# A change to a kernel

A Trainium2 kernel in raw Bass. Each change is traced through the code before it is run; then its result is given, and at the end why.

## The inputs

From the reference program:

~~~python
D_MODEL = 1024
BATCH = 1
SEQ = 256
DEPTH = 2
RMS_EPS = 1e-6
Q_BLOCK = 128
NEG_INF = -1e30
T5_BUCKETS = 32
T5_MAX_EXACT = T5_BUCKETS // 2
T5_MAX_DISTANCE = 1024
DIFF_HEADS = 4
DIFF_HEAD_DIM = 64
DIFF_QK_WIDTH = DIFF_HEADS * 2 * DIFF_HEAD_DIM
DIFF_V_WIDTH = DIFF_HEADS * 2 * DIFF_HEAD_DIM
MOBA_HEADS = 4
MOBA_HEAD_DIM = 128
MOBA_BLOCK = 256
MOBA_TOPK = 3
MOBA_Q_CHUNK = 32
MOBA_WIDTH = MOBA_HEADS * MOBA_HEAD_DIM
MLA_HEADS = 8
MLA_Q_RANK = 256
MLA_KV_RANK = 128
MLA_NOPE_DIM = 64
MLA_ROPE_DIM = 32
MLA_V_DIM = 64
MLA_WIDTH = MLA_HEADS * MLA_V_DIM
ROPE_THETA = 10000.0
N_BRANCH = 3
BRANCH_WIDTH = 512
N_BIAS_HEADS = DIFF_HEADS + MOBA_HEADS
D_FF = 4 * D_MODEL
IN_SPLITS = (DIFF_QK_WIDTH, DIFF_QK_WIDTH, DIFF_V_WIDTH,
             MOBA_WIDTH, MOBA_WIDTH, MOBA_WIDTH,
             MLA_Q_RANK, MLA_KV_RANK, MLA_ROPE_DIM,
             N_BRANCH * D_MODEL)
IN_OFFSETS = tuple(sum(IN_SPLITS[:i + 1]) for i in range(len(IN_SPLITS) - 1))
def setup_inputs(seed=0):
    out = dict(first_inputs(seed))
    for name, value in second_inputs(seed + 1).items():
        if name != "x":
            out[name + "_2"] = value
    return out
def setup_inputs(seed=0):
    import zlib
    import numpy as np
    out = dict(_drawn_inputs(seed))
    spreads = {}
    factors = {'mla_q_norm': 6.193,
     'mla_kv_norm': 3.008,
     'dn_a_log_2': 5.673,
     'dn_norm_2': 64.0,
     'rk_w2_2': 8.0,
     'rk_a0_2': 4.594,
     'rk_k_k_2': 24.247,
     'rk_k_a_2': 9.051,
     'rk_ln_w_2': 64.0,
     'rk_ln_b_2': 64.0,
     'hy_conv_b_2': 8.0,
     'hy_ffn_b1_2': 7.375,
     'hy_ffn_b2_2': 5.408,
     'hy_ffn_b3_2': 5.146,
     'hy_ffn_freq_2': 8.0,
     'hy_deltas_2': 5.603,
     'ple_norm_2': 4.477,
     'ln_g_2': 4.058,
     'ln_b_2': 3.922}
    for name, (base, spread) in spreads.items():
        noise = np.random.default_rng([zlib.crc32(name.encode()), seed]).standard_normal(out[name].shape)
        drawn = base * np.exp(spread * noise) if base else spread * noise
        out[name] = jnp.asarray(drawn.astype(out[name].dtype))
    for name, factor in factors.items():
        out[name] = (out[name] * factor).astype(out[name].dtype)
    return out
~~~

## The kernel

This version passes the check below. Parts that the changes do not touch are left out, as marked.

~~~python
import math
import numpy as np
import concourse.bass as bass
from concourse import mybir
from concourse.alu_op_type import AluOpType as ALU
FP32 = mybir.dt.float32
FP32R = mybir.dt.float32r
INT32 = mybir.dt.int32
ACT = mybir.ActivationFunctionType
AX = mybir.AxisListType
P = 128
S = 256
TT = S // P
D = 1024
KT = D // P
# ... lines 16 to 44 left out
HY_ORDER, HY_SHORT, HY_EMB, HY_F = 2, 3, 33, 64
# ... lines 46 to 52 left out
def const_tables():
# ... lines 54 to 94 left out
    ang = 2.0 * np.pi * ((t * f) % (2 * S)) / (2 * S)
    alt = np.where(np.arange(S) % 2 == 0, 1.0, -1.0)
    tiles = lambda m: m.reshape(TT, P, -1).transpose(1, 0, 2).reshape(P, -1)
    re, im = np.cos(ang), -np.sin(ang)
# ... lines 99 to 113 left out
    fb = np.linspace(1e-4, 15, 16, dtype=f32)[None, :]
    an = (f32(2.0 * math.pi / S) * np.arange(S, dtype=f32)[:, None] * fb).astype(f32)
    feats = np.zeros((P, S))
# ... lines 117 to 134 left out
def split(ap, *dims):
    if len(dims) == 1:
        return ap
    names = "abcde"[:len(dims)]
    return ap.rearrange(f"p ({' '.join(names)}) -> p {' '.join(names)}", **dict(zip(names, dims)))
# ... lines 140 to 147 left out
    def same(self, *event):
        if event:
            assert event not in self.counts.made, event
            self.counts.made[event] = (self.name, self.n)
# ... lines 152 to 154 left out
        self.engine, self.passed = engine, {}
    def wait_ge(self, *events):
        for event in events:
            name, value = (self.name, self.n) if event is self else self.counts.value(event)
            if value > self.passed.get(name, 0):
                self.passed[name] = value
                self.engine.wait_ge(self.counts.signals[name].sem, value)
# ... lines 162 to 168 left out
    def bank(self, use):
        return self.first.banks[use] if self.first else 0
class Kernel:
    def __init__(self, nc, dram, table_at, table_words, counts):
        self.nc, self.dram, self.table_at, self.counts = nc, dram, table_at, counts
        self.T = Engine(counts, nc, "tensor_done", nc.tensor)
        self.V = Engine(counts, nc, "vector_done", nc.vector)
        self.A = Engine(counts, nc, "scalar_done", nc.scalar)
        self.G = Engine(counts, nc, "gpsimd_done", nc.gpsimd)
        self.SP = Engine(counts, nc, "sync_done", nc.sync)
        self.slot_loaded = [Signal(counts, nc, f"slot{j}_loaded", 16) for j in range(RAW_SLOTS)]
        self.x_loaded, self.skew_loaded, self.cols_loaded, self.small_loaded, self.rows_loaded, self.scratch_stored, self.out_stored = [
            Signal(counts, nc, name, 16) for name in ("x_loaded", "skew_loaded", "cols_loaded", "small_loaded", "rows_loaded",
                                                      "scratch_stored", "out_stored")]
# ... lines 183 to 191 left out
        self.cut = [self.take_parts(f"weights{j}", PIECE) for j in range(CUT_SLOTS)]
        self.tables_at = self.top
        self.tables = self.take(table_words)
        self.pieces, self.piece = [], {}
# ... lines 196 to 213 left out
    def table(self, name):
        at, n = self.table_at[name]
        return self.tables[:, at:at + n]
    def claim(self, *use, bank=None):
        if bank is None:
            bank = self.turn % self.ring
            self.turn += 1
        if self.bank_use[bank] is not None:
            self.T.wait_ge(("free", *self.bank_use[bank]))
        self.bank_use[bank] = use
        self.counts.banks[use] = bank
        return self.banks[bank]
    def bank(self, *use):
        return self.banks[self.counts.bank(use)]
# ... lines 228 to 243 left out
    def load_piece(self):
        p, nc, SP = self.loaded, self.nc, self.SP
        self.loaded += 1
        dims, src = self.pieces[p]
        if p >= RAW_SLOTS:
            SP.wait_ge(("low", p - RAW_SLOTS))
# ... lines 250 to 255 left out
    def high_of_next(self):
        p, nc, A = self.cut_high, self.nc, self.A
# ... lines 258 to 264 left out
        for j, (lo, hi) in enumerate(self.halves(p)):
            nc.scalar.activation(high[:, lo:hi], self.raw[p % RAW_SLOTS][:, lo:hi], ACT.Copy).then_inc(*A("high", p, j))
    def low_of_next(self):
        p, nc, V = self.cut_low, self.nc, self.V
# ... lines 269 to 272 left out
        for j, (lo, hi) in enumerate(self.halves(p)):
# ... lines 274 to 287 left out
    def pair(self, use, piece, xT, *ready, kt=KT, bank=None):
        T = self.T
        b = self.claim(*use, bank=bank)
        T.wait_ge(*ready)
        p, w = self.weights(piece, kt, S)
        for j in range(2):
            for kk in range(kt):
                ins = self.product(b[:, j * S:(j + 1) * S], [part[:, kk, j * P:(j + 1) * P] for part in w],
                                   [part[:, kk, :] for part in xT], kk == 0, kk == kt - 1)
        ins.then_inc(*T(*use))
        T.same("used", p)
    def token_major(self, use, pieces, xT, n, *ready):
        T = self.T
# ... lines 301 to 319 left out
        nc, T = self.nc, self.T
# ... lines 321 to 326 left out
                    ins = nc.tensor.transpose(b[:, j * P:(j + 1) * P], src[:, t, (g + j) * P:(g + j + 1) * P], self.table("ident"))
                ins.then_inc(*T(*use, t, g))
    def turn_scalar(self, use, dst, tiles):
        nc, A = self.nc, self.A
        for t in range(TT):
            for g in range(0, tiles, 4):
                n = min(4, tiles - g)
                A.wait_ge((*use, t, g))
                nc.scalar.activation(dst[0][:, g:g + n, t * P:(t + 1) * P], split(self.bank(*use, t, g), 4, P)[:, 0:n, :],
                                     ACT.Copy).then_inc(*A("high", *use, t, g))
    def turn_vector(self, use, dst, tiles):
        nc, V = self.nc, self.V
# ... lines 339 to 347 left out
        nc, V = self.nc, self.V
# ... lines 349 to 353 left out
        nc, A = self.nc, self.A
        A.wait_ge(("variance", *tag))
        nc.scalar.activation(out, out, ACT.Sqrt).then_inc(*A("deviation", *tag))
    def wrapped_vector(self, tag, angle, turns, work, quarter, *ready):
        nc, V = self.nc, self.V
        magic = 1.5 * 2.0 ** 23
        V.wait_ge(*ready)
        nc.vector.tensor_scalar(turns, angle, 1.0 / (2.0 * math.pi), 0.25 * quarter, ALU.mult, ALU.add).then_inc(*V())
        for m in (magic, -magic):
            V.wait_ge(V)
            nc.vector.tensor_scalar(turns, turns, m, None, ALU.add).then_inc(*V())
        c1, c2 = 6.28125, 0.0019350051879882812
        src = angle
        for c in (c1, c2, 2.0 * math.pi - c1 - c2):
            V.wait_ge(V)
            nc.vector.scalar_tensor_tensor(work, turns, -c, src, ALU.mult, ALU.add).then_inc(*V())
            src = work
        if quarter:
            V.wait_ge(V)
            nc.vector.tensor_scalar(work, work, 0.5 * math.pi * quarter, None, ALU.add).then_inc(*V())
        V.wait_ge(V)
        nc.vector.tensor_scalar(work, work, PI_IN, -PI_IN, ALU.min, ALU.max).then_inc(*V("wrapped", *tag))
    def sine_scalar(self, tag, out, work):
        nc, A = self.nc, self.A
        A.wait_ge(("wrapped", *tag))
        nc.scalar.activation(out, work, ACT.Sin).then_inc(*A("sine", *tag))
# ... lines 380 to 398 left out
        self.hT = k.take_parts("hT", KT, S)
# ... lines 400 to 466 left out
def first_sync(k, f):
    nc, SP, dram = k.nc, k.SP, k.dram
# ... lines 469 to 471 left out
    SP.wait_ge(("rel_ones",))
    nc.sync.dma_start(f.diff_v[0:BUCKETS, 0, 0:N_BIAS], dram["rel_bias"]).then_inc(*small())
    nc.sync.dma_start(f.diff_v[:, 1, 0:TT].bitcast(INT32), dram["positions"]).then_inc(*small("positions_loaded"))
    SP.wait_ge(("rel_copied",))
    diag = dram["diagonals"]
    nc.sync.dma_start(diag[:, 0:REL_W], f.moba_v[0:N_BIAS, 0, 0:REL_W]).then_inc(*k.scratch_stored("diagonals_stored"))
    SP.wait_ge(("diagonals_stored",))
# ... lines 479 to 485 left out
    for l in range(DEPTH):
        broadcast = lambda name: dram[name][l:l + 1, :].partition_broadcast(P)[:, 0, :]
        if l:
            SP.wait_ge(("layer_done", l - 1))
# ... lines 490 to 495 left out
        SP.wait_ge(("weighed", "mix", l, 1, 1), ("headsT", l, 2, 3))
# ... lines 497 to 500 left out
    nc, T, table = k.nc, k.T, k.table
# ... lines 502 to 518 left out
def projections_tensor(k, f, l):
    nc, T = k.nc, k.T
    k.turn_tensor(("normed", "mix", l), split(f.flat_junk, TT, D), KT, [[("normed_by", "mix", l, t)] for t in range(TT)])
    h_ready = ("cut", "normed", "mix", l)
# ... lines 523 to 533 left out
            ins = nc.tensor.transpose(b[:, t * P:(t + 1) * P], f.low[:, t, j * P:(j + 1) * P], k.table("ident"))
# ... lines 535 to 568 left out
            ins = nc.tensor.transpose(b[:, j * S + t * P:j * S + (t + 1) * P], rot[:, t, j * P:(j + 1) * P], k.table("ident"))
# ... lines 570 to 573 left out
        ins = nc.tensor.transpose(b[:, t * P:(t + 1) * P], f.kr[:, t, :], k.table("ident"))
    ins.then_inc(*T("krT", l))
def gate_tensor(k, f, l, n):
    T = k.T
# ... lines 578 to 581 left out
        ins = k.product(b[:, m * S:(m + 1) * S], [part[:, kk, m * P:(m + 1) * P] for part in w],
                        [part[:, kk, :] for part in f.hT], kk == 0, kk == KT - 1)
# ... lines 584 to 589 left out
    T = k.T
# ... lines 591 to 608 left out
    nc, T, table = k.nc, k.T, k.table
# ... lines 610 to 627 left out
            ins = nc.tensor.transpose(b[:, j * P:(j + 1) * P], s[:, j * P:(j + 1) * P], table("ident"))
# ... lines 629 to 643 left out
                    ins = nc.tensor.transpose(b[:, t * P:(t + 1) * P], f.heads_out[:, t, j * P:(j + 1) * P], table("ident"))
# ... lines 645 to 666 left out
    nc, T = k.nc, k.T
# ... lines 668 to 687 left out
def first_vector(k, f):
    nc, V, table = k.nc, k.V, k.table
# ... lines 690 to 695 left out
    turns, work = f.moba_v[:, 1, 128:160], f.moba_v[:, 1, 160:192]
# ... lines 697 to 715 left out
    nc, V, x = k.nc, k.V, f.x
# ... lines 717 to 727 left out
    nc, V = k.nc, k.V
# ... lines 729 to 735 left out
    nc, V, stats, x = k.nc, k.V, f.stats, f.x
# ... lines 737 to 743 left out
def projections_vector(k, f, l):
    nc, V, stats = k.nc, k.V, f.stats
# ... lines 746 to 785 left out
    V.wait_ge(V, ("sine", "cos"))
# ... lines 787 to 797 left out
    work = f.junk[:, 1, 0:128]
    V.wait_ge(("cols_loaded", l))
    nc.vector.tensor_tensor(work.rearrange("p (a b) -> p a b", a=2), lam[:, 0::2, :], lam[:, 1::2, :], ALU.mult).then_inc(*V())
    V.wait_ge(V)
    nc.vector.tensor_reduce(stats[:, 16:18], split(work, 2, 64), AX.X, ALU.add).then_inc(*V("lambda_sums", l))
# ... lines 803 to 810 left out
    nc, V = k.nc, k.V
# ... lines 812 to 829 left out
    nc, V = k.nc, k.V
# ... lines 831 to 844 left out
    nc, V, stats = k.nc, k.V, f.stats
# ... lines 846 to 931 left out
    nc, V = k.nc, k.V
# ... lines 933 to 946 left out
def first_scalar(k, f):
    nc, A = k.nc, k.A
    k.high_of_next()
    for h in range(N_BIAS):
        A.wait_ge(("bias", h))
        nc.scalar.activation(f.bias[:, h, :], k.bank("bias", h)[:, 0:SCORE_W], ACT.Copy).then_inc(*A("free", "bias", h))
    work = f.moba_v[:, 1, 160:192]
# ... lines 954 to 966 left out
    nc, A = k.nc, k.A
# ... lines 968 to 973 left out
    nc, A = k.nc, k.A
# ... lines 975 to 979 left out
def projections_scalar(k, f, l):
    nc, A, stats = k.nc, k.A, f.stats
    normed_scalar(k, f, ("mix", l), *([("x_loaded",)] if l == 0 else [("layer_done", l - 1)]))
    for n in range(6):
        if n in (2, 5):
# ... lines 985 to 987 left out
            nc.scalar.activation((f.diff_v if n == 2 else f.moba_v)[:, 1, :], k.bank("v", l, n, 1), ACT.Copy).then_inc(*A("free", "v", l, n, 1))
        else:
            k.high_of_next()
            A.wait_ge(("qk", l, n, 0))
            nc.scalar.activation(f.qkT[:, n - n // 3, 0:2, :], split(k.bank("qk", l, n, 0), 2, S), ACT.Copy).then_inc(*A("free", "qk", l, n, 0))
# ... lines 993 to 996 left out
    nc.scalar.activation(f.low[:, 1, :], k.bank("low", l, 1)[:, 0:LOW], ACT.Copy).then_inc(*A("free", "low", l, 1))
# ... lines 998 to 1013 left out
    for m0 in (0, 2):
        A.wait_ge(("kn", l, m0))
        nc.scalar.activation(f.knT[:, m0:m0 + 2, :], split(k.bank("kn", l, m0), 2, S), ACT.Copy).then_inc(*A("free", "kn", l, m0))
    for t in range(TT):
        A.wait_ge(("mla_v", l, t))
        nc.scalar.activation(f.mla_v[:, t, :], k.bank("mla_v", l, t), ACT.Copy).then_inc(*A("free", "mla_v", l, t))
# ... lines 1020 to 1023 left out
    nc, A = k.nc, k.A
# ... lines 1025 to 1036 left out
def branch_scalar(k, f, l, g, half):
    nc, A = k.nc, k.A
    k.high_of_next()
    yield
    for m0 in (0, 2):
        tile = 4 * half + m0
        if g == N_BRANCH - 1:
            A.wait_ge(("added", l, g, tile))
            nc.scalar.activation(f.hT[0][:, tile:tile + 2, :], f.mixT[:, tile:tile + 2, :], ACT.Copy).then_inc(*A("high", "mix", l, tile))
        yield
def attention_scalar(k, f, l):
    nc, A = k.nc, k.A
# ... lines 1049 to 1055 left out
    def weighted(job):
# ... lines 1057 to 1060 left out
        nc.scalar.activation(f.probsT[job % 2], k.bank("turned", l, job)[:, 0:SCORE_W], ACT.Copy).then_inc(*A("free", "turned", l, job))
# ... lines 1062 to 1086 left out
def mlp_scalar(k, f, l):
    nc, A = k.nc, k.A
    for i in range(TURNS):
        for j in range(2):
# ... lines 1091 to 1099 left out
            nc.scalar.activation(f.hidden[j][0], f.u[j], ACT.Copy).then_inc(*A("high", "hidden", l, i, j))
# ... lines 1101 to 1112 left out
def gate_gpsimd(k, f, l, n):
    nc, G = k.nc, k.G
    G.wait_ge(("free", "gate", l, n))
    nc.gpsimd.tensor_scalar(f.gates[n], f.gates[n], 0.5, 0.5, ALU.mult, ALU.add).then_inc(*G("gate_made", l, n))
def branch_gpsimd(k, f, l, g, half):
    nc, G = k.nc, k.G
    if g == 0:
        return
    for m0 in (0, 2):
        tile = 4 * half + m0
        gate, mix = f.gates[4 * g + tile // 2], f.mixT[:, tile:tile + 2, :]
        G.wait_ge(("free", "branch", l, g, half, m0), G)
        nc.gpsimd.tensor_tensor(mix, mix, gate, ALU.add).then_inc(*G("added", l, g, tile))
# ... lines 1126 to 1129 left out
        self.x, self.mixed, self.hT = x, mixed, hT
# ... lines 1131 to 1144 left out
def close_sync(k, i, c):
    nc, SP, dram = k.nc, k.SP, k.dram
    SP.wait_ge(*[("mixer_done", i, e) for e in "TVAG"])
# ... lines 1148 to 1161 left out
    nc, V, stats, x = k.nc, k.V, c.stats, c.x
# ... lines 1163 to 1178 left out
        cut = slice(half * WB, (half + 1) * WB)
# ... lines 1180 to 1201 left out
        cut = slice(half * WB, (half + 1) * WB)
# ... lines 1203 to 1210 left out
def close_scalar(k, i, c):
    nc, A, stats = k.nc, k.A, c.stats
    A.wait_ge(("close_rows", i))
    nc.scalar.activation(c.pT[0], c.pT_in, ACT.Copy).then_inc(*A("high", "pT", i))
    for half in range(2):
        cut = slice(half * WB, (half + 1) * WB)
        k.high_of_next()
        for t in range(TT):
# ... lines 1219 to 1222 left out
            nc.scalar.activation(c.e[:, t, cut], b, ACT.Copy).then_inc(*A("free", "ple", i, half, t))
# ... lines 1224 to 1236 left out
        cut = slice(half * WB, (half + 1) * WB)
# ... lines 1238 to 1248 left out
        self.hT = k.take_parts("hT_even", KT, S)
# ... lines 1250 to 1258 left out
        self.U, self.work, self.rhs = take(WB), take(WB), take(WB)
# ... lines 1260 to 1310 left out
def even_sync(k, e):
    nc, SP, dram, small = k.nc, k.SP, k.dram, k.small_loaded
    SP.wait_ge(("layer_done", DEPTH - 1))
# ... lines 1314 to 1337 left out
    T = k.T
# ... lines 1339 to 1350 left out
    T = k.T
# ... lines 1352 to 1364 left out
    nc, T = k.nc, k.T
# ... lines 1366 to 1368 left out
        ins = nc.tensor.matmul(b[:, h * P:(h + 1) * P], left(h), right(h), start=True, stop=True)
    ins.then_inc(*T(*use))
def four_transposes(k, use, src, *ready):
    nc, T = k.nc, k.T
# ... lines 1373 to 1375 left out
        ins = nc.tensor.transpose(b[:, h * P:(h + 1) * P], src(h), k.table("ident"))
    ins.then_inc(*T(*use))
def l2_tensor(k, e, tag, squares, sel, fill):
    nc, T = k.nc, k.T
# ... lines 1380 to 1392 left out
    for t in range(TT):
        b = k.claim("l2_rows", *tag, t)
        T.wait_ge(("l2_scale", *tag))
        for j in range(4):
            for q in range(n):
                at = (t * 4 + j) * n + q
                ins = nc.tensor.matmul(b[q * rows:(q + 1) * rows, j * P:(j + 1) * P], sums[:, at:at + 1].to_broadcast([P, rows]),
                                       k.table("ident"), start=True, stop=True)
# ... lines 1401 to 1418 left out
def solve_tensor(k, e, tag, inv, which, rhs, U, work, width, fill, *ready):
    nc, T = k.nc, k.T
    for j, (mats, right, wait) in enumerate(((e.XT, rhs, ready), (e.masked, U, [("solved", *tag, 0)]), (e.XT, work, [("solved", *tag, 1)]))):
        b = k.claim("solve", *tag, j)
        T.wait_ge(("inverse", *inv), *wait)
        for i, u in enumerate(which):
# ... lines 1425 to 1427 left out
def even_tensor(k, e):
    nc, T, table = k.nc, k.T, k.table
    k.turn_tensor(("even_xT",), e.x, KT, [[("layer_done", DEPTH - 1)]] * TT)
    h_ready = ("cut", "even_xT")
    for part in range(3):
        for m0 in (0, 2):
            k.pair(("conv", part, m0), ("conv", part, m0), e.hT, h_ready)
    k.ring = 6
    fill = Filler(silu_tensor(k, e, "dn"), shifted_tensor(k, e), silu_tensor(k, e, "rk"))
    k.token_major(("ab",), [(("ab",), KT)], e.hT, DN_AB, h_ready)
# ... lines 1438 to 1449 left out
def delta_tensor(k, e, d, fill):
    nc, T, table = k.nc, k.T, k.table
# ... lines 1452 to 1461 left out
    for c in range(TT):
        cut = slice(c * P, (c + 1) * P)
        for right, name in ((0, "AT"), (1, "NT")):
            four_tensor(k, (name, d, c), lambda h: e.qkvT[:, 1, h, cut], lambda h: e.qkvT[:, right, h, cut], ("l2_done", "k"))
        four_tensor(k, ("beta", d, c), lambda h: beta[:, c, h:h + 1].to_broadcast([P, P]), lambda h: table("ident"))
# ... lines 1467 to 1469 left out
    rhs4, U4, work4 = (split(a, 4, P) for a in (e.rhs, e.U, e.work))
# ... lines 1471 to 1473 left out
        cut, tag = slice(c * P, (c + 1) * P), ("dn", d, step)
# ... lines 1475 to 1486 left out
    nc, T, table = k.nc, k.T, k.table
# ... lines 1488 to 1515 left out
def rwkv_step_tensor(k, e, d, step):
    nc, T, table = k.nc, k.T, k.table
    no_fill = lambda n=1: None
    c = step if d == 0 else TT - 1 - step
    cut, tag = slice(c * P, (c + 1) * P), ("rk", d, step)
    for h in range(RK_HEADS):
        hr = slice(64 * (h % 2), 64 * (h % 2) + 64)
        b = k.claim("M", *tag, h)
        T.wait_ge(("decayed", d))
        for j, left in enumerate((e.dbT, e.dkT)):
            ins = nc.tensor.matmul(b[:, j * 2 * P:(j + 1) * 2 * P], left[hr, h // 2, cut], e.arT[hr, h // 2, :, cut],
# ... lines 1527 to 1529 left out
    def pair_sums(use, terms, through_state, *ready):
        b = k.claim(*use)
        T.wait_ge(*ready)
        for m in range(RK_PAIRS):
# ... lines 1534 to 1536 left out
            for h in (2 * m, 2 * m + 1):
                for j, (which, right) in enumerate(terms):
# ... lines 1539 to 1545 left out
    solve_tensor(k, e, tag, tag, range(8), heads(e.rhs), heads(e.U), heads(e.work), 64, no_fill, ("rhs", *tag))
    pair_sums(("o", *tag), [(1, e.U), (3, e.v_tok[:, c, :])], 1, ("solved", *tag, 2))
    if step == 0:
# ... lines 1549 to 1552 left out
        for m in range(RK_PAIRS):
            ms = slice(m * P, (m + 1) * P)
            nc.tensor.matmul(b[:, ms], e.db_tok[:, ms], e.U[:, ms], start=True, stop=False)
# ... lines 1556 to 1563 left out
    nc, V = k.nc, k.V
# ... lines 1565 to 1582 left out
    nc, V = k.nc, k.V
# ... lines 1584 to 1597 left out
        cut = slice(t * P, (t + 1) * P)
# ... lines 1599 to 1603 left out
    nc, V = k.nc, k.V
# ... lines 1605 to 1608 left out
def invert_vector(k, e, tag, NT, d, fill, *ready):
    nc, V = k.nc, k.V
    X, XT, masked = e.X, e.XT, e.masked
    level = lambda i: k.table(f"level{d}_{i}").unsqueeze(1).to_broadcast([P, 8, P])
    ident8 = k.table("ident").unsqueeze(1).to_broadcast([P, 8, P])
# ... lines 1614 to 1629 left out
                nc.vector.tensor_tensor(part, part, split(k.bank(use, *tag, i, g), 4, P), ALU.subtract).then_inc(*V("free", use, *tag, i, g))
                V.same(name, *tag, i + 1, g)
    nc.vector.tensor_tensor(masked, NT, level(LEVELS - 1), ALU.mult).then_inc(*V("inverse", *tag))
def solve_vector(k, tag, U, n, width, fill):
    nc, V = k.nc, k.V
# ... lines 1635 to 1637 left out
    nc.vector.tensor_tensor(U, U, split(k.bank("solve", *tag, 2)[:, 0:n * width], n, width), ALU.subtract).then_inc(*V("solved", *tag, 2))
    V.same("free", "solve", *tag, 2)
    fill()
def even_vector(k, e):
    nc, V, table = k.nc, k.V, k.table
# ... lines 1643 to 1647 left out
    k.turn_vector(("even_xT",), e.hT, KT)
    for part in range(3):
        for m0 in (0, 2):
            k.low_of_next()
            r = e.raw[m0 // 2]
            V.wait_ge(("free", "conv", part, m0), ("even_loaded",))
# ... lines 1654 to 1698 left out
    nc, V = k.nc, k.V
# ... lines 1700 to 1728 left out
def delta_vector(k, e, d, fill):
    nc, V, table = k.nc, k.V, k.table
# ... lines 1731 to 1753 left out
            nc.vector.tensor_tensor(dst[:, us], split(k.bank(name, d, c), 4, P), decay[:, us], ALU.mult).then_inc(*V("free", name, d, c))
# ... lines 1755 to 1761 left out
    rhs4, U4, work4 = (split(a, 4, P) for a in (e.rhs, e.U, e.work))
    for step in range(TT):
# ... lines 1764 to 1790 left out
        else:
# ... lines 1792 to 1794 left out
            nc.vector.tensor_tensor(o, o, e.work, ALU.add).then_inc(*V())
def rwkv_vector(k, e):
    nc, V, table = k.nc, k.V, k.table
# ... lines 1798 to 1820 left out
    for t in range(TT):
        o = e.o_rk[:, t, :]
        o8, w8 = split(o, 8, 64), split(e.work, 8, 64)
# ... lines 1824 to 1832 left out
        nc.vector.tensor_tensor(e.work, o, o, ALU.mult).then_inc(*V())
# ... lines 1834 to 1844 left out
        nc.vector.tensor_tensor(o, o, e.work, ALU.add).then_inc(*V())
# ... lines 1846 to 1848 left out
    nc, V, table = k.nc, k.V, k.table
# ... lines 1850 to 1857 left out
    upto, before = split(flat(tmp), 8, P), split(flat(cur), 8, P)
# ... lines 1859 to 1879 left out
def rwkv_step_vector(k, e, d, step):
    nc, V, table = k.nc, k.V, k.table
# ... lines 1882 to 1893 left out
    solve_vector(k, tag, split(e.U, 8, 64), 8, 64, no_fill)
# ... lines 1895 to 1897 left out
        ins = nc.vector.tensor_copy(o, k.bank("o", *tag))
    else:
        ins = nc.vector.tensor_tensor(o, o, k.bank("o", *tag), ALU.add)
# ... lines 1901 to 1910 left out
    nc, A = k.nc, k.A
# ... lines 1912 to 1918 left out
def shifted_scalar(k, e):
    nc, A = k.nc, k.A
    for n in range(7):
# ... lines 1922 to 1925 left out
        nc.scalar.activation(e.raw[n % 2][:, :, 2:2 + S], split(k.bank("shifted", n), 2, S), ACT.Copy).then_inc(*A("free", "shifted", n))
        yield
def l2_scalar(k, e, tag, n, fill):
    nc, A = k.nc, k.A
# ... lines 1930 to 1935 left out
def tokens_scalar(k, tag, dst, fill):
    nc, A = k.nc, k.A
    A.wait_ge(("tokens", *tag, 1))
    nc.scalar.activation(dst[:, 1, :], k.bank("tokens", *tag, 1), ACT.Copy).then_inc(*A("free", "tokens", *tag, 1))
    A.same("tokens_done", *tag, 1)
    fill()
def invert_scalar(k, e, tag, fill):
    nc, A = k.nc, k.A
    fill()
    fill()
    for i in range(LEVELS - 2):
        for g in range(2):
            A.wait_ge(("nx", *tag, i, g))
            nc.scalar.activation(e.NX[:, 4 * g:4 * g + 4], split(k.bank("nx", *tag, i, g), 4, P), ACT.Copy).then_inc(*A("free", "nx", *tag, i, g))
def solve_scalar(k, tag, U, work, n, width, fill):
    nc, A = k.nc, k.A
    for j, dst in ((0, U), (1, work)):
        A.wait_ge(("solve", *tag, j))
        nc.scalar.activation(dst, split(k.bank("solve", *tag, j)[:, 0:n * width], n, width), ACT.Copy).then_inc(*A("solved", *tag, j))
# ... lines 1955 to 1957 left out
def even_scalar(k, e):
    nc, A, table = k.nc, k.A, k.table
    A.wait_ge(("layer_done", DEPTH - 1))
    k.turn_scalar(("even_xT",), e.hT, KT)
    for part in range(3):
        for m0 in (0, 2):
            k.high_of_next()
            A.wait_ge(("conv", part, m0), ("conv_done", part - 1, m0) if part else ("raw_zeroed", 0))
            nc.scalar.activation(e.raw[m0 // 2][:, :, 2:2 + S], split(k.bank("conv", part, m0), 2, S), ACT.Copy
                                 ).then_inc(*A("free", "conv", part, m0))
# ... lines 1968 to 1993 left out
def delta_scalar(k, e, d, fill):
    nc, A = k.nc, k.A
    Gc, tail, eG = (e.dn_column(j) for j in (5, 6, 7))
    U4, work4 = (split(a, 4, P) for a in (e.U, e.work))
# ... lines 1998 to 2008 left out
    for step in range(TT):
# ... lines 2010 to 2012 left out
        if step == 0:
            fill()
            A.wait_ge(("kU", *tag))
            nc.scalar.activation(e.state, k.bank("kU", *tag), ACT.Copy).then_inc(*A("free", "kU", *tag))
            A.same("state", "dn", d)
            fill()
def rwkv_scalar(k, e):
    nc, A = k.nc, k.A
# ... lines 2021 to 2032 left out
    for d in range(2):
# ... lines 2034 to 2048 left out
        for step in range(TT):
# ... lines 2050 to 2052 left out
            solve_scalar(k, tag, split(e.U, 8, 64), split(e.work, 8, 64), 8, 64, no_fill)
            if step == 0:
                for name, dst in (("db", e.db_tok), ("dk", e.dk_tok)):
                    A.wait_ge((name, *tag))
                    nc.scalar.activation(dst, k.bank(name, *tag), ACT.Copy).then_inc(*A("free", name, *tag))
    for t in range(TT):
        k.rstd_scalar(("o_rk", t), e.stats[:, 80:88])
def invert_gpsimd(k, e, tag, NT, d):
    nc, G = k.nc, k.G
    for i in range(LEVELS - 2):
        if i == 0:
            G.wait_ge(("level0", *tag, 1), ("xt", *tag, 0, 0))
        else:
            G.wait_ge(("nx", *tag, i - 1, 1))
        nc.gpsimd.tensor_tensor(e.masked, NT, k.table(f"level{d}_{i + 1}").unsqueeze(1).to_broadcast([P, 8, P]), ALU.mult
                                ).then_inc(*G("masked", *tag, i))
def even_gpsimd(k, e):
# ... lines 2070 to 2074 left out
    k.G.same("mixer_done", 0, "G")
class OddPlaces:
    def __init__(self, k, x):
# ... lines 2078 to 2080 left out
        self.hT = k.take_parts("hT_odd", KT, S)
        self.free_at = free_at = k.top
        self.cols = cols = take(100)
        self.xv = take(3, TT, D)
        self.H = take(5, D)
        self.U, self.Y = take(4, D), take(4, D)
# ... lines 2087 to 2089 left out
        self.sine = take(4, S)
        self.w123 = take(3, HY_F)
        self.norm = take(D)
        self.sums = take(KT)
        over = self.U.rearrange("p a b -> p (a b)")
        self.raw = [split(over[:, j * 2 * (S + 4):(j + 1) * 2 * (S + 4)], 2, S + 4) for j in range(2)]
        self.conv = [split(over[:, (4 + j) * WB:(5 + j) * WB], 2, S) for j in range(2)]
        self.mag = split(over, 2, TT, D)
        self.ft = split(self.Y.rearrange("p a b -> p (a b)"), 2, TT, D)
        self.cw, self.cb = split(cols[:, 0:72], HY_SHORT, 24), cols[:, 72:96]
        self.fb, self.freq = cols[0:HY_F, 96:99], cols[0:HY_F, 99:100]
        self.hid = self.sine[0:HY_F, 0, :]
        self.close = ClosePlaces(k, 1, x, self.mixed, self.hT, free_at)
        k.top = self.floor
HALVES = [slice(hf * WB, (hf + 1) * WB) for hf in range(2)]
def odd_pieces(k):
    w_in = k.dram["odd_w_in"].rearrange("(k p) n -> p k n", p=P)
    for i in range(3):
        for m in range(4):
            k.columns(("hy", i, m), w_in, i * D + m * S)
    for hf in range(2):
        k.by_rows(("silu", "hy", hf), w_in, HY_XV + hf * WB)
# ... lines 2112 to 2120 stand in the diff
    small.same("odd_loaded")
    k.load_beyond(("silu", "hy", 1, 1))
    for n in range(HY_ORDER):
        SP.wait_ge(*([("filter_made", n - 1, 1), ("filter", n - 1, 1, 1, TT - 1)] if n else [("silu", "hy", 1, t) for t in range(TT)]))
        nc.sync.dma_start(o.deltas.rearrange("p a b -> p (a b)"),
                          dram["hy_deltas"][:, n * 2 * D:(n + 1) * 2 * D].partition_broadcast(P)[:, 0, :]).then_inc(*rows())
        nc.sync.dma_start(o.filter_w[0:HY_F, :], dram["hy_out"][:, n * 2 * D:(n + 1) * 2 * D]).then_inc(*rows("filter_loaded", n))
        if n:
            SP.wait_ge(("gated", n - 1, 1, TT - 1))
        nc.sync.dma_start(o.skip, dram["hy_skip"][n:n + 1, :].partition_broadcast(P)[:, 0, :]).then_inc(*small("skip_loaded", n))
    close_sync(k, 1, o.close)
def odd_tensor(k, o):
# ... lines 2133 to 2160 stand in the diff
        for f in range(2):
            for t in range(TT):
                b, at = k.claim("filter", n, hf, f, t), (2 * f + hf) * WB
                T.wait_ge(("filter_loaded", n), ("sine", "hid", 2))
                nc.tensor.matmul(b, o.hid[:, t * P:(t + 1) * P], o.filter_w[0:HY_F, at:at + WB], start=True, stop=True
                                 ).then_inc(*T("filter", n, hf, f, t))
    for hf in range(2):
# ... lines 2168 to 2173 left out
    for hf in range(2):
        b = k.claim("norm", n, hf)
        T.wait_ge(("over_filter_sums", n, hf))
        for j in range(4):
            ins = nc.tensor.matmul(b[:, j * P:(j + 1) * P], o.sums[:, 4 * hf + j:4 * hf + j + 1].to_broadcast([P, P]), table("ident"),
# ... lines 2179 to 2183 left out
    for hf, cut in enumerate(HALVES):
        for tile, (which, left) in enumerate(spectrum):
# ... lines 2186 to 2190 left out
def spectrum_tensor(k, o, n):
    nc, T, table = k.nc, k.T, k.table
    dft = [split(table(name), TT, S) for name in ("dft_re", "dft_im_signal")]
    idft = split(table("idft"), 4, S)
    for hf, cut in enumerate(HALVES):
        for tile in range(4):
            b = k.claim("signal", n, hf, tile)
            T.wait_ge(("gated", n - 1, hf, TT - 1) if n else ("free", "hyT", 2, 3))
            for t in range(TT):
                ins = nc.tensor.matmul(b, dft[tile // 2][:, t, (tile % 2) * P:(tile % 2 + 1) * P], o.xv[:, 2, t, cut], start=t == 0,
                                       stop=t == TT - 1)
            ins.then_inc(*T("signal", n, hf, tile))
# ... lines 2203 to 2209 stand in the diff
def odd_vector(k, o):
    nc, V = k.nc, k.V
    V.wait_ge(("closed", 0))
    for r in o.raw:
# ... lines 2214 to 2230 stand in the diff
                    if tap == 0:
                        ins = nc.vector.tensor_scalar(y[:, q, :], r[:, q, 1:1 + S], o.cw[:, 0, f:f + 1], o.cb[:, f:f + 1], ALU.mult, ALU.add)
                    else:
                        if q == 0:
                            V.wait_ge(V)
                        ins = nc.vector.scalar_tensor_tensor(y[:, q, :], r[:, q, 1 + tap:1 + tap + S], o.cw[:, tap, f:f + 1], y[:, q, :],
# ... lines 2237 to 2242 stand in the diff
        filter_vector(k, o, n)
        spectrum_vector(k, o, n)
    V.wait_ge(V)
    for t in range(TT):
        V.wait_ge(("free", "silu", "hy", 1, t))
# ... lines 2248 to 2253 stand in the diff
        for f in range(2):
            for t in range(TT):
                V.wait_ge(("filter", n, hf, f, t), ("filter_decay", n, hf, f, t))
                nc.vector.tensor_tensor(ft[:, f, t, cut], ft[:, f, t, cut], k.bank("filter", n, hf, f, t), ALU.mult
# ... lines 2258 to 2260 left out
    for hf, cut in enumerate(HALVES):
# ... lines 2262 to 2271 left out
    for hf, cut in enumerate(HALVES):
        for tile in range(5):
            V.wait_ge(("spectrum", n, hf, tile), ("free", "norm", n, hf))
            nc.vector.tensor_tensor(o.H[:, tile, cut], k.bank("spectrum", n, hf, tile), o.norm[:, cut], ALU.mult
                                    ).then_inc(*V("free", "spectrum", n, hf, tile))
def spectrum_vector(k, o, n):
# ... lines 2278 to 2291 stand in the diff
            V.wait_ge(V, ("skip_loaded", n), ("signal", n, hf, 3))
            nc.vector.tensor_tensor(s, s, o.skip[:, cut], ALU.mult).then_inc(*V())
            V.wait_ge(V, ("inverse", n, hf, t))
            nc.vector.tensor_tensor(s, s, k.bank("inverse", n, hf, t), ALU.add).then_inc(*V("free", "inverse", n, hf, t))
            V.wait_ge(V)
            nc.vector.tensor_tensor(s, s, o.xv[:, n, t, cut], ALU.mult).then_inc(*V("gated", n, hf, t))
def odd_scalar(k, o):
# ... lines 2299 to 2326 stand in the diff
    A.wait_ge(("filter_loaded", n))
    nc.scalar.activation(deltas, deltas, ACT.Abs).then_inc(*A())
    A.wait_ge(A)
    if n:
        A.wait_ge(("inverse", n - 1, 1, TT - 1))
    for hf, cut in enumerate(HALVES):
# ... lines 2333 to 2338 left out
    for hf, cut in enumerate(HALVES):
        A.wait_ge(("norm", n, hf))
        nc.scalar.activation(o.norm[:, cut], k.bank("norm", n, hf), ACT.Copy).then_inc(*A("free", "norm", n, hf))
def spectrum_scalar(k, o, n):
    nc, A = k.nc, k.A
    for hf, cut in enumerate(HALVES):
        for tile in range(4):
            A.wait_ge(("signal", n, hf, tile), ("spectrum", n, hf, 4))
            nc.scalar.activation(o.U[:, tile, cut], k.bank("signal", n, hf, tile), ACT.Copy).then_inc(*A("free", "signal", n, hf, tile))
def odd_gpsimd(k, o):
    nc, G, ft, U, H, Y = k.nc, k.G, o.ft, o.U, o.H, o.Y
    for n in range(HY_ORDER):
        for hf, cut in enumerate(HALVES):
            G.wait_ge(("sums", n, hf))
            nc.gpsimd.tensor_tensor(o.mag[:, 0, :, cut], ft[:, 0, :, cut], ft[:, 1, :, cut], ALU.add).then_inc(*G("summed", n, hf))
        for hf, cut in enumerate(HALVES):
            for tile in range(2):
# ... lines 2356 to 2367 stand in the diff
    k = Kernel(nc, dram, table_at, table_words, counts)
    x = k.take(TT, D)
    by_tokens = lambda ap: ap.rearrange("b (t p) d -> p (b t) d", p=P)
# ... lines 2371 to 2382 left out
    k.SP.wait_ge(("closed", 1))
    nc.sync.dma_start(by_tokens(dram["out"]), x).then_inc(*k.out_stored("stored"))
    k.SP.wait_ge(("stored",))
# ... lines 2386 to 2427 left out
def declare_and_build(nc, arrays, first=None):
    dram = {name: nc.dram_tensor(f"{name}_dram", a.shape, mybir.dt.from_np(a.dtype), kind="ExternalInput").ap()
            for name, a in arrays.items()}
    dram["diagonals"] = nc.dram_tensor("diagonals", (N_BIAS, REL_W + 1), FP32).ap()
    dram["out"] = nc.dram_tensor("out_dram", (1, S, D), FP32, kind="ExternalOutput").ap()
# ... lines 2433 to 2443 left out
~~~

## The check

Each version is built for the chip and then run in the instruction-level simulator with its race detector on. The run must end, and the outputs must be finite and agree with the reference within bounds. A version can fail by a data race, a semaphore race, a deadlock, NaN or inf, wrong values, a read of memory that it has not written, or a refusal by the build. The simulator fills memory that was never written with NaN and refuses most reads of bytes that still belong to an earlier tile. The race detector takes semaphore waits and drains, with what follows from them, as order. Queue order serves between TensorE's matmuls and transposes, except in the row-tile case below; on another engine it does not order a compute instruction's write after an earlier compute instruction's read, whatever the distance. It also counts as data races, when nothing orders them, two engines on one PSUM bank and 32-partition quadrant, reads included; two matmuls from different row tiles of one tiling mode into one bank and quadrant; and two Pool instructions in which different Q7 cores both read or both write the same 16 partitions, the cores being counted from each operand's start partition. A wait on an engine's compute instruction covers its earlier compute instructions. Most reads of SBUF or PSUM bytes last written under another tensor's name are refused, padding included.

## Change 1, to the kernel above

~~~diff
--- before.py
+++ after.py
@@ -2112,9 +2112,9 @@
     close_pieces(k, 1)
 def odd_sync(k, o):
     nc, SP, dram, small, rows = k.nc, k.SP, k.dram, k.small_loaded, k.rows_loaded
-    SP.wait_ge(("closed", 0))
     at, n = dram["tables_all"].shape[1], dram["tables_odd"].shape[1]
     nc.sync.dma_start(k.tables[:, at:at + n], dram["tables_odd"]).then_inc(*small())
+    SP.wait_ge(("closed", 0))
     nc.sync.dma_start(o.cols, dram["odd_cols"]).then_inc(*small())
     for j, (name, n) in enumerate((("hy_w1", HY_EMB), ("hy_w2", HY_F), ("hy_w3", HY_F))):
         nc.sync.dma_start(o.w123[0:n, j, :], dram[name]).then_inc(*small())
@@ -2133,28 +2133,36 @@
     nc, T, table = k.nc, k.T, k.table
     k.turn_tensor(("odd_xT",), o.x, KT, [[("closed", 0)]] * TT)
     h_ready = ("cut", "odd_xT")
-    for j, n in enumerate((HY_EMB, HY_F, HY_F)):
-        b = k.claim("hid", j)
-        T.wait_ge(("odd_loaded",), *([("sine", "hid", j - 1)] if j else []))
-        nc.tensor.matmul(b[0:HY_F, 0:S], o.w123[0:n, j, :], o.hid if j else table("feats")[0:n, :], start=True, stop=True
-                         ).then_inc(*T("hid", j))
-    for i in range(3):
-        for m in range(4):
-            k.pair(("hy", i, m), ("hy", i, m), o.hT, h_ready)
-            b = k.claim("hyT", i, m)
-            T.wait_ge(("hy_conv", i, m))
-            for t in range(TT):
-                for q in range(2):
-                    ins = nc.tensor.transpose(b[:, (2 * t + q) * P:(2 * t + q + 1) * P], o.conv[m % 2][:, q, t * P:(t + 1) * P],
-                                              table("ident"))
-            ins.then_inc(*T("hyT", i, m))
+    pieces = [(i, m) for i in range(3) for m in range(4)]
+    for n, (i, m) in enumerate(pieces):
+        k.pair(("hy", i, m), ("hy", i, m), o.hT, h_ready)
+        if n < 3:
+            hidden_tensor(k, o, n)
+        if n:
+            conv_turned_tensor(k, o, *pieces[n - 1])
     for hf in range(2):
         k.token_major(("silu", "hy", hf), k.halves_of(("silu", "hy", hf)), o.hT, WB, h_ready)
+        if hf == 0:
+            conv_turned_tensor(k, o, *pieces[-1])
     for n in range(HY_ORDER):
         filter_tensor(k, o, n)
         spectrum_tensor(k, o, n)
     T.same("mixer_done", 1, "T")
     close_tensor(k, 1, o.close)
+def hidden_tensor(k, o, j):
+    nc, T, n = k.nc, k.T, (HY_EMB, HY_F, HY_F)[j]
+    b = k.claim("hid", j)
+    T.wait_ge(("odd_loaded",), *([("sine", "hid", j - 1)] if j else []))
+    nc.tensor.matmul(b[0:HY_F, 0:S], o.w123[0:n, j, :], o.hid if j else k.table("feats")[0:n, :], start=True, stop=True
+                     ).then_inc(*T("hid", j))
+def conv_turned_tensor(k, o, i, m):
+    nc, T = k.nc, k.T
+    b = k.claim("hyT", i, m)
+    T.wait_ge(("hy_conv", i, m))
+    for t in range(TT):
+        for q in range(2):
+            ins = nc.tensor.transpose(b[:, (2 * t + q) * P:(2 * t + q + 1) * P], o.conv[m % 2][:, q, t * P:(t + 1) * P], k.table("ident"))
+    ins.then_inc(*T("hyT", i, m))
 def filter_tensor(k, o, n):
     nc, T, table = k.nc, k.T, k.table
     for hf in range(2):
@@ -2203,7 +2211,7 @@
     for hf, cut in enumerate(HALVES):
         for t in range(TT):
             b = k.claim("inverse", n, hf, t)
-            T.wait_ge(("real_product", n, hf), ("imaginary_product", n, hf))
+            T.wait_ge(("imaginary_product", n, hf, 1))
             for kk in range(4):
                 ins = nc.tensor.matmul(b, idft[:, kk, t * P:(t + 1) * P], o.Y[:, kk, cut], start=kk == 0, stop=kk == 3)
             ins.then_inc(*T("inverse", n, hf, t))
@@ -2214,17 +2222,11 @@
         nc.vector.memset(r.rearrange("p a b -> p (a b)"), 0.0).then_inc(*V())
     V.same("raw_zeroed", 1)
     k.turn_vector(("odd_xT",), o.hT, KT)
-    for j in range(3):
-        ang, turns, work = (o.sine[0:HY_F, m, :] for m in (1, 2, 3))
-        V.wait_ge(("hid", j), ("odd_loaded",))
-        nc.vector.tensor_scalar(ang, k.bank("hid", j)[0:HY_F, 0:S], o.fb[:, j:j + 1], o.freq, ALU.add, ALU.mult
-                                ).then_inc(*V("free", "hid", j))
-        k.wrapped_vector(("hid", j), ang, turns, work, 0, V)
     for i in range(3):
         for m in range(4):
             k.low_of_next()
             r, y = o.raw[m % 2], o.conv[m % 2]
-            V.wait_ge(("free", "hy", i, m), *([("hyT", i, m - 2) if m >= 2 else ("hyT", i - 1, m + 2)] if i or m >= 2 else []))
+            V.wait_ge(("free", "hy", i, m), ("odd_loaded",), *([("hyT", i, m - 2) if m >= 2 else ("hyT", i - 1, m + 2)] if i or m >= 2 else []))
             for tap in range(HY_SHORT):
                 for q in range(2):
                     f = i * 8 + m * 2 + q
@@ -2237,6 +2239,8 @@
                                                              ALU.mult, ALU.add)
                     ins.then_inc(*V())
             V.same("hy_conv", i, m)
+            if i == 0 and m < 3:
+                hidden_vector(k, o, m)
     for _ in range(4):
         k.low_of_next()
     for n in range(HY_ORDER):
@@ -2248,6 +2252,13 @@
         nc.vector.tensor_tensor(o.mixed[:, t, :], o.mixed[:, t, :], o.xv[:, 2, t, :], ALU.mult).then_inc(*V())
     V.same("mixer_done", 1, "V")
     close_vector(k, 1, o.close)
+def hidden_vector(k, o, j):
+    nc, V = k.nc, k.V
+    ang, turns, work = (o.sine[0:HY_F, m, :] for m in (1, 2, 3))
+    V.wait_ge(("hid", j), ("odd_loaded",))
+    nc.vector.tensor_scalar(ang, k.bank("hid", j)[0:HY_F, 0:S], o.fb[:, j:j + 1], o.freq, ALU.add, ALU.mult
+                            ).then_inc(*V("free", "hid", j))
+    k.wrapped_vector(("hid", j), ang, turns, work, 0, V)
 def filter_vector(k, o, n):
     nc, V, ft, mag = k.nc, k.V, o.ft, o.mag
     for hf, cut in enumerate(HALVES):
@@ -2278,14 +2289,17 @@
     nc, V, U, H, Y = k.nc, k.V, o.U, o.H, o.Y
     for hf, cut in enumerate(HALVES):
         for tile in range(2):
-            re, im, hr, hi, yr = U[:, tile, cut], U[:, 2 + tile, cut], H[:, tile, cut], H[:, 2 + tile, cut], Y[:, tile, cut]
+            re, im, hr, hi, yr, yi = (a[:, b, cut] for a, b in ((U, tile), (U, 2 + tile), (H, tile), (H, 2 + tile), (Y, tile), (Y, 2 + tile)))
             V.wait_ge(("free", "signal", n, hf, 3), ("summed", n, hf), V)
-            nc.vector.tensor_tensor(yr, re, hr, ALU.mult).then_inc(*V())
-            V.wait_ge(("re_read", n, hf, tile), V)
+            nc.vector.tensor_tensor(yr, re, hr, ALU.mult).then_inc(*V("re_read", n, hf, tile))
+            V.wait_ge(("re_product", n, hf, tile), V)
             nc.vector.tensor_tensor(re, im, hi, ALU.mult).then_inc(*V("im_read", n, hf, tile))
             V.wait_ge(V)
             nc.vector.tensor_tensor(yr, yr, re, ALU.subtract).then_inc(*V("real_product", n, hf, tile))
-        V.same("real_product", n, hf)
+        for tile in range(2):
+            im, yi = U[:, 2 + tile, cut], Y[:, 2 + tile, cut]
+            V.wait_ge(("im_product", n, hf, tile))
+            nc.vector.tensor_tensor(yi, yi, im, ALU.add).then_inc(*V("imaginary_product", n, hf, tile))
     for hf, cut in enumerate(HALVES):
         for t in range(TT):
             s = o.xv[:, 2, t, cut]
@@ -2299,28 +2313,35 @@
     nc, A = k.nc, k.A
     A.wait_ge(("closed", 0))
     k.turn_scalar(("odd_xT",), o.hT, KT)
-    for j in range(3):
-        k.sine_scalar(("hid", j), o.hid, o.sine[0:HY_F, 3, :])
+    pieces = [(i, m) for i in range(3) for m in range(4)]
     for i in range(3):
         for m in range(4):
             k.high_of_next()
             A.wait_ge(("hy", i, m), *([("hy_conv", i, m - 2) if m >= 2 else ("hy_conv", i - 1, m + 2)] if i or m >= 2 else
                                       [("raw_zeroed", 1)]))
             nc.scalar.activation(o.raw[m % 2][:, :, 2:2 + S], split(k.bank("hy", i, m), 2, S), ACT.Copy).then_inc(*A("free", "hy", i, m))
-            A.wait_ge(("hyT", i, m))
-            nc.scalar.activation(o.xv[:, i, :, m * 2 * P:(m + 1) * 2 * P], split(k.bank("hyT", i, m), TT, 2 * P), ACT.Copy
-                                 ).then_inc(*A("free", "hyT", i, m))
+            if i == 0 and m < 3:
+                k.sine_scalar(("hid", m), o.hid, o.sine[0:HY_F, 3, :])
+            if i + m:
+                conv_turned_scalar(k, o, *pieces[4 * i + m - 1])
     for hf, cut in enumerate(HALVES):
         k.high_of_next()
         k.high_of_next()
         for t in range(TT):
             A.wait_ge(("silu", "hy", hf, t))
             nc.scalar.activation(o.mixed[:, t, cut], k.bank("silu", "hy", hf, t), ACT.Silu).then_inc(*A("free", "silu", "hy", hf, t))
+        if hf == 0:
+            conv_turned_scalar(k, o, *pieces[-1])
     for n in range(HY_ORDER):
         filter_scalar(k, o, n)
         spectrum_scalar(k, o, n)
     A.same("mixer_done", 1, "A")
     close_scalar(k, 1, o.close)
+def conv_turned_scalar(k, o, i, m):
+    nc, A = k.nc, k.A
+    A.wait_ge(("hyT", i, m))
+    nc.scalar.activation(o.xv[:, i, :, m * 2 * P:(m + 1) * 2 * P], split(k.bank("hyT", i, m), TT, 2 * P), ACT.Copy
+                         ).then_inc(*A("free", "hyT", i, m))
 def filter_scalar(k, o, n):
     nc, A = k.nc, k.A
     deltas = o.deltas.rearrange("p a b -> p (a b)")
@@ -2356,12 +2377,9 @@
                 re, im, hi, yi = U[:, tile, cut], U[:, 2 + tile, cut], H[:, 2 + tile, cut], Y[:, 2 + tile, cut]
                 own = H[:, 1 if tile else 4, cut]
                 G.wait_ge(("free", "signal", n, hf, 3), ("free", "spectrum", n, hf, 4))
-                nc.gpsimd.tensor_tensor(yi, re, hi, ALU.mult).then_inc(*G("re_read", n, hf, tile))
+                nc.gpsimd.tensor_tensor(yi, re, hi, ALU.mult).then_inc(*G("re_product", n, hf, tile))
                 G.wait_ge(("im_read", n, hf, tile))
-                nc.gpsimd.tensor_tensor(im, im, own, ALU.mult).then_inc(*G())
-                G.wait_ge(G)
-                nc.gpsimd.tensor_tensor(yi, yi, im, ALU.add).then_inc(*G())
-            G.same("imaginary_product", n, hf)
+                nc.gpsimd.tensor_tensor(im, im, own, ALU.mult).then_inc(*G("im_product", n, hf, tile))
     G.same("mixer_done", 1, "G")
 def build(nc, dram, table_at, table_words, first):
     counts = Counts(first)
~~~

### Trace

1. The hunks, in order.
   - odd_sync: the DMA of `tables_odd` into `k.tables[:, at:at + n]`, counted on `small_loaded`, moves ahead of `SP.wait_ge(("closed", 0))`.
   - odd_tensor: the three `hid` matmuls and the `hyT` transposes are interleaved with the pairs, each transpose one piece late. The claim order of PSUM banks changes.
   - inverse: the wait becomes `("imaginary_product", n, hf, 1)`.
   - odd_vector: the sine preparation moves into the conv loop, and conv gains `("odd_loaded",)`.
   - spectrum_vector and odd_gpsimd: the final add into `yi` moves from GpSimd to VectorE; `re_product` and `im_product` are new.
   - odd_scalar: the sines and the `xv` copies are reordered to match.

2. Early table load. Can it overwrite tables still in use by the even layer? The even mixer reads `level{d}_{i}` on VectorE and GpSimd, and these may share the columns from `at`. `close_sync` opens with `SP.wait_ge(*[("mixer_done", i, e) for e in "TVAG"])`, and a wait on a compute instruction covers earlier compute instructions of its engine. With the close of layer 0 issued on SP before odd_sync, every even-mixer read is over before the DMA starts. The close needs transposes at most, through `ident`, which the first layers, the even mixer and the odd mixer all read, so it lies in `tables_all`. The call that ends even_sync and the body of close_tensor are left out; the printed lines leave no reader of the overwritten columns.

3. Could the early increments of `small_loaded` fill an earlier wait? The DMA page of the Trainium skill warns that two DMAs in flight on one semaphore can let a wait on the first pass early. Even-layer waits such as `("even_loaded",)` are past by `mixer_done`. The close's own load carries `("close_rows", i)`; its signal is in left-out lines 1148-1161. The name fits `rows_loaded`, the signal odd_sync binds to `rows`, but this cannot be settled. Inside odd_sync, `odd_loaded` counts every small load up to it, and the next small load waits for `("silu", "hy", 1, t)`. TensorE issues those after it waits for `hy_conv` 2,3, behind VectorE's wait on `odd_loaded`. No odd wait is overtaken.

4. Deadlock in the new order, first trips. TensorE: pair 00, hid0, pair 01, hid1, hyT00, pair 02, hid2, hyT01, pair 03, hyT02. VectorE: conv00, hidden0, conv01, hidden1, conv02, hidden2, conv03. ScalarE: copy 00, sine0, copy 01, sine1, hyT00 copy, copy 02, sine2, hyT01 copy.
   - hid1 needs sine0, which needs hidden0, which needs hid0: all earlier.
   - conv02 needs hyT00, which follows hid1, which needs sine0: earlier on every queue.
   - copy 02 needs `hy_conv` 00.
   - conv03 needs hyT01, which follows hid2, which needs sine1, which needs hidden1: earlier.

   A middle trip, n=6: pair 12, then hyT11; hyT11 needs conv 11, whose buffer needed hyT 03, issued at n=8-3=5. That count is loose: hyT 03 is piece 3 and is issued at n=4, still earlier. The last: pair 23, hyT22, silu half 0, hyT23, silu half 1. ScalarE evacuates in that same order, and VectorE runs its four low cuts after conv23. No cycle appears.

5. Weight cuts. ScalarE and VectorE still call their cut functions once per piece, before the copy or conv. Were a cut at trip n to wait for the pair of trip n to be used, that pair would follow only sine n-1 and hyT n-2, which both engines have served by the end of trip n-1. The close is the same for any smaller lead.

6. Bank reuse. `claim` waits for the previous use's `free`. With a ring of 6, claims run hy00, hid0, hy01, hid1, hyT00, hy02, then hid2 on hy00's bank, hyT01 on hid0's, hy03 on hy01's, hyT02 on hid1's, hy10 on hyT00's. Each is freed before its user can block: hid0 by hidden0 and hyT00 by ScalarE in trip 1. At the tail, silu 10 takes hyT21's bank, freed in trip 11. With a ring of 4, hy n takes hy n-2's bank in the steady part, freed two trips earlier. No engine shares a bank without that wait.

7. Sine buffers. Does hidden1 overwrite `work` while sine0 reads it? hidden1 waits `("hid", 1)`, and hid1 waits `("sine", "hid", 0)`. ScalarE's write of `o.hid` for sine1 follows `wrapped` 1, which follows hid1's read. `ang` and `turns` are safe through the same chain. The `conv` and `raw` views lie in U: raw in words 0-1039, conv in words 2048-3071. They do not touch `o.sine`. `cw`, `cb` now have their own `odd_loaded` wait, replacing the one removed with the hidden block.

8. Late `xv` copy of piece 2,3. The signal matmuls wait `("free", "hyT", 2, 3)`, which covers every earlier ScalarE copy. VectorE reads `xv[:, n]` only after `inverse`, downstream of it. The transposes finish reading `conv` before the filter matmuls, and VectorE's filter products wait for those, so `mag` over U is not early on the printed path.

9. Products. Tile 0: VectorE writes `yr` from `re`; GpSimd writes `yi` from `re` and signals `re_product`. VectorE waits for `re_product` and for itself, then overwrites `re` with `im*hi` and signals `im_read`. GpSimd waits for that before it overwrites `im`. VectorE's add waits `im_product`, and GpSimd's earlier `yi` write is covered. GpSimd's tile 1 starts after tile 0's `im_product`, whose need is `im_read` of tile 0 only, so VectorE's tile-1 wait is met. The operands are SBUF fp32, legal for VectorE.

10. Readers of Y. Does dropping `real_product` from the inverse wait leave `yr` open? Both `yr` subtracts precede the two adds on VectorE, and a wait on add 1 covers them. The second `n`: ScalarE rewrites Y after `inverse` of n-1; VectorE's later self-waits finish its reads of U; GpSimd's reads of H are covered by `im_product`. GpSimd's next write of U waits for `sums`, behind all of that.

11. Weighing. Every new order closes on a printed wait. The riskiest access is the early `tables_odd` DMA. Its bytes are closed by `close_sync`'s `mixer_done` wait, and its count depends on the unseen signal of `close_rows`. The forecast is a pass, with a semaphore race as the main alternative.

Verdict before the run: it passes the check (chance of passing: 77 in 100).

### Result

The version passed the check. It also gave the right result on a Trainium2 chip.

## Why change 1 passed

A near version failed with a data race:

~~~text
RaceCondition: Single-core race (core 0)
READ(place101_151) without proper synchronization with prior op WRITE(place101_151) that updates small_loaded to 224, but this READ only waited on small_loaded >= 192. The prior op is SDMA packets on HWDGE queue of SP (qSPDynamicHW) engines 0,1,2,3,4,5,6,7,8,9,10,11,12,13,14,15 (#220 on engine 0).
Prior Instruction I-13865 :  SP DMACopy wait:S[vector_done]>=1463 out=[dt.float32@place101_151_set:[[100, 128], [1, 100]]] in=[dt.float32@odd_cols_dram_set:[[100, 128], [1, 100]]] queue=qSPDynamicHW mode=Copy oob_is_err=True cce_op=AluOpType.bypass single_packet=False ant_dge_precooked=True  update:S[small_loaded]+=16
[cut]
~~~

From that version to this one:

~~~diff
--- before.py
+++ after.py
@@ -2227,5 +2227,5 @@
             k.low_of_next()
             r, y = o.raw[m % 2], o.conv[m % 2]
-            V.wait_ge(("free", "hy", i, m), *([("hyT", i, m - 2) if m >= 2 else ("hyT", i - 1, m + 2)] if i or m >= 2 else []))
+            V.wait_ge(("free", "hy", i, m), ("odd_loaded",), *([("hyT", i, m - 2) if m >= 2 else ("hyT", i - 1, m + 2)] if i or m >= 2 else []))
             for tap in range(HY_SHORT):
                 for q in range(2):
~~~

The weak place is the first convolution on VectorE, which reads `o.cw[:, 0, f:f + 1]` and `o.cb[:, f:f + 1]` out of `cols`. Before the change, the sine block stood ahead of it and its `V.wait_ge(("hid", j), ("odd_loaded",))` covered those reads. The change moves its three rounds behind the first three convolutions, so convolution 0,0 would come first with no wait for the load. `("free", "hy", i, m)` does not help: the first pair precedes `hid` 0, where TensorE first waits for `odd_loaded`, and the ScalarE copy that frees the pair does not wait for `hid` 0. The added `("odd_loaded",)` in the convolution's own wait restores the order.

The near version differs only in lacking that wait. Its message names the `odd_cols` DMA, bringing `small_loaded` to 224, and a read that waited only for 192. By the printed DMAs, `tables_odd` brings the count to 208, `odd_cols` to 224 and the three `hy_w` loads to 272, so `odd_loaded` asks for 272. The reader is not named; likely it is that first `tensor_scalar`. Later convolutions follow `hidden_vector`, which waits too.

The deciding rule is the checker's: semaphore waits and what follows from them make order. The Trainium skill's DMA page agrees that only the full count means the data has landed. The near version on a chip: not run.

The trace in hindsight. Step 7 decided it: "`cw`, `cb` now have their own `odd_loaded` wait, replacing the one removed with the hidden block". Step 11 nevertheless ranked the early `tables_odd` DMA as riskiest, which the near run does not bear out.

Step 6 is false in "freed in trip 11": counted from 0 as elsewhere in the trace, ScalarE frees `hyT` 2,1, piece 9, in trip 10. Step 4's "n=8-3=5" is false; the step itself corrects it to 4. Step 5's "sine n-1" is off by one: pair n follows `hid` n-1, which waits for sine n-2, and this earlier need leaves the step's conclusion standing.

Steps 2, 3 and 5 rested on left-out lines. The pass settles, for the checker, step 3's doubt about `small_loaded`, step 2's about readers of the overwritten columns and step 5's about the weight cuts.

To carry over. When a block that waits for a load is moved behind another reader of the same buffer on that engine, check that the reader now in front waits for the load itself.
